# A change to a kernel

A Trainium2 kernel in Tile for eight cores. Each change is traced through the code before it is run; then its result is given, and at the end why.

## The inputs

From the reference program:

~~~python
D_MODEL = 1024
BATCH = 1
SEQ = 1024
DEPTH = 2
GRID_W = 64
CTX_LEN = 256
N_MIXERS = 2
N_HEADS = 16
HEAD_DIM = D_MODEL // N_HEADS
N_DIRS = 2
DECAY_LORA = 64
AAA_LORA = 64
MV_LORA = 32
GATE_LORA = 128
FOURIER_GROUPS = 4
MLP_HIDDEN = 4 * D_MODEL
N_MOD = 6
RMS_EPS = 1e-6
LNX_EPS = 64e-5
L2_EPS = 1e-24
kernel_name = 'hybrid_rwkv7_fnet_adaln_block'
_drawn_inputs = setup_float32
def setup_float32(seed: int = 0) -> dict:
    key = jax.random.key(0)
    ks = iter(jax.random.split(key, 40))
    D = D_MODEL
    F = MLP_HIDDEN
    n_a = (DEPTH + 1) // 2
    n_b = DEPTH // 2
    n_v = n_a - 1
    def nrm(shape, s):
        return jax.random.normal(next(ks), shape, jnp.float32) * s
    def unif(shape, lo, hi):
        return jax.random.uniform(next(ks), shape, jnp.float32, minval=lo, maxval=hi)
    return {
        'x': nrm((BATCH, SEQ, D), 1.0),
        'c': nrm((BATCH, D), 1.0),
        'ctx': nrm((BATCH, CTX_LEN, D), 1.0),
        'c_ctx': nrm((D,), 1.0),
        'norm1_g': 1.0 + nrm((DEPTH, D), 0.02),
        'norm2_g': 1.0 + nrm((DEPTH, D), 0.02),
        'mod_w': nrm((DEPTH, D, N_MOD * D), 0.5 * D ** -0.5),
        'mod_b': nrm((DEPTH, N_MOD * D), 0.02),
        'mlp_w1': nrm((DEPTH, D, F), D ** -0.5),
        'mlp_w2': nrm((DEPTH, F, D), F ** -0.5),
        'rk_mu': unif((n_a, 6, D), 0.0, 1.0),
        'rk_wr': nrm((n_a, D, D), D ** -0.5),
        'rk_wk': nrm((n_a, D, D), D ** -0.5),
        'rk_wv': nrm((n_a, D, D), D ** -0.5),
        'rk_wo': nrm((n_a, D, D), D ** -0.5),
        'rk_w0': unif((n_a, N_DIRS, D), -3.0, 0.5),
        'rk_w1': nrm((n_a, N_DIRS, D, DECAY_LORA), D ** -0.5),
        'rk_w2': nrm((n_a, N_DIRS, DECAY_LORA, D), 0.5 * DECAY_LORA ** -0.5),
        'rk_a0': nrm((n_a, N_DIRS, D), 0.1),
        'rk_a1': nrm((n_a, N_DIRS, D, AAA_LORA), D ** -0.5),
        'rk_a2': nrm((n_a, N_DIRS, AAA_LORA, D), 0.5 * AAA_LORA ** -0.5),
        'rk_v0': 0.5 + nrm((n_v, D), 0.1),
        'rk_v1': nrm((n_v, D, MV_LORA), D ** -0.5),
        'rk_v2': nrm((n_v, MV_LORA, D), 0.5 * MV_LORA ** -0.5),
        'rk_g1': nrm((n_a, D, GATE_LORA), D ** -0.5),
        'rk_g2': nrm((n_a, GATE_LORA, D), GATE_LORA ** -0.5),
        'rk_kk': 0.85 + nrm((n_a, D), 0.02),
        'rk_ka': 1.0 + nrm((n_a, D), 0.02),
        'rk_rk': nrm((n_a, N_HEADS, HEAD_DIM), 0.1),
        'rk_lnx_w': 1.0 + nrm((n_a, D), 0.02),
        'rk_lnx_b': nrm((n_a, D), 0.02),
        'ft_wo': nrm((n_b, D, D), D ** -0.5),
        'final_g': 1.0 + nrm((D,), 0.02),
    }
def setup_float32(seed=0):
    import zlib
    import numpy as np
    out = dict(_drawn_inputs(seed))
    spreads = {}
    factors = {'ctx': 36.584,
     'c_ctx': 58.816,
     'norm1_g': 7.446,
     'norm2_g': 35.328,
     'rk_w1': 40.792,
     'rk_w2': 41.12,
     'rk_a0': 7.859,
     'rk_kk': 64.0,
     'rk_ka': 8.0,
     'rk_lnx_w': 64.0,
     'rk_lnx_b': 64.0,
     'final_g': 2.717,
     'rk_w0': 8.0,
     'ft_wo': 8.0}
    for name, (base, spread) in spreads.items():
        noise = np.random.default_rng([zlib.crc32(name.encode()), seed]).standard_normal(out[name].shape)
        drawn = base * np.exp(spread * noise) if base else spread * noise
        out[name] = __import__('jax').numpy.asarray(drawn.astype(out[name].dtype))
    for name, factor in factors.items():
        out[name] = (out[name] * factor).astype(out[name].dtype)
    return out
def setup_inputs():
    return {k: jnp.asarray(v).astype(jnp.bfloat16) for k, v in setup_float32(0).items()}
~~~

## The kernel

This version passes the check below. Parts that the changes do not touch are left out, as marked.

~~~python
import math
import ml_dtypes
import numpy as np
from concourse import bass, mybir
from concourse.kernels.custom_comms.mesh import (
    tile_mesh_allgather_device,
    tile_mesh_alltoall_device,
)
AF = mybir.ActivationFunctionType
ALU = mybir.AluOpType
BF = mybir.dt.bfloat16
F32 = mybir.dt.float32
PSUM = bass.MemoryType.PSUM
ALL = [list(range(8))]
C8 = ("core_a", "core_b", "hbm")
CDEC = math.exp(-0.5)
NF = 6
def input_shard_spec():
    return {
        "rk_w0": (None, None, C8),
        "rk_w2": (None, None, None, C8),
        "rk_a0": (None, None, C8),
# ... lines 23 to 30 left out
def _b16(a):
    return np.ascontiguousarray(a.astype(ml_dtypes.bfloat16))
def _consts():
# ... lines 34 to 68 left out
    cl = np.cos(ang) / 32
    sl = np.sin(ang) / 32
    m = np.arange(256)
    ang = 2 * np.pi * np.outer(m, m) / 256
    cs = np.concatenate([np.cos(ang), np.sin(ang)], 1) / 16
    return _b16(packed), off, o, _b16(rs), _b16(cl), _b16(sl), _b16(cs)
def kernel(tc, ins, outs):
    nc = tc.nc
    te, ve, sc, gp, sp = nc.tensor, nc.vector, nc.scalar, nc.gpsimd, nc.sync
    packed, coff, cw, rsn, cln, sln, csn = _consts()
    d_const = nc.inline_tensor(packed, name="c_packed")
# ... lines 80 to 87 left out
    def bc(ap, axis, n):
        u = ap.unsqueeze(axis)
        shape = list(u.shape)
        shape[axis] = n
        return u.to_broadcast(shape)
    with tc.manual_schedule(engines={mybir.EngineType.SP}), tc.sbuf_pool(
        name="per", bufs=1, reuse_waits="tile"
    ) as per, tc.psum_pool(name="ppj", bufs=1) as ppj, tc.psum_pool(name="pps", bufs=5) as pps, tc.psum_pool(
        name="ppc", bufs=2
    ) as ppc:
        def ps(name, dt=F32, shape=None, pool=None):
            return (pool or pps).tile(shape or [128, 512], dt, name=name, tag="ps")
        K = per.tile([128, cw], BF, name="K")
        ident = K[:, 0:128]
        junk = ppj.tile([128, 512], F32, name="junk")
        def cst(k):
            o, w = coff[k]
            return K[:, o : o + w]
        def warm(rhs, n):
            for _ in range(n):
                te.matmul(junk[:], ident, rhs, start=True, stop=True)
        def wtile(i, name, pool=None):
            return (pool or per).tile([128, 8, 1024], BF, name=name, tag=f"w1q{i}")
        c2 = per.tile([128, 2, 8], BF, name="c2")
        xown = per.tile([128, 1024], BF, name="xown")
        modL0 = per.tile([128, 32], F32, name="modL0")
        modL1 = per.tile([128, 48], F32, name="modL1")
        att = per.tile([128, 1024], BF, name="att")
        mhalf = per.tile([128, 1], F32, name="mhalf")
        s2 = per.tile([128, 2, 8], BF, name="s2")
        rwa = per.tile([128, 82], BF, name="rwa")
        rwb = per.tile([128, 19], BF, name="rwb")
        ms2 = per.tile([128, 10], F32, name="ms2")
        mr2 = per.tile([128, 8, 10], F32, name="mr2")
        mw2 = per.tile([128, 8, 1024], BF, name="mw2", tag="woB")
# ... lines 123 to 125 left out
        rT = wkp.tile([128, 1024], BF, name="rT")
        kT = wkp.tile([128, 1280], BF, name="kT")
        vT = wkp.tile([128, 1280], BF, name="vT")
        gT = wkp.tile([128, 1024], BF, name="gT")
        lr = wkp.tile([128, 8, 448], BF, name="lr")
        KK = wkp.tile([128, 1280], BF, name="KK")
        ksq = wkp.tile([128, 1280], BF, name="ksq")
        krf = wkp.tile([128, 20], F32, name="krf")
        krh = wkp.tile([128, 20], BF, name="krh")
        u = [wkp.tile([128, 1280], F32, name=f"u{d}") for d in range(2)]
        ic = [wkp.tile([128, 1280], BF, name=f"ic{d}") for d in range(2)]
        prmf = wkp.tile([128, 9], F32, name="prmf")
        prmh = wkp.tile([128, 4], F32, name="prmh")
        w2l = wkp.tile([128, 2, 128], BF, name="w2l")
        a2l = wkp.tile([128, 2, 128], BF, name="a2l")
        g2l = wkp.tile([128, 128], BF, name="g2l")
        rsm = wkp.tile([128, 512], BF, name="rsm")
        mw3 = wkp.tile([128, 8, 256], BF, name="mw3")
        p1_cm = tc.sbuf_pool(name="ph1", bufs=1, reuse_waits="tile")
        p1 = p1_cm.__enter__()
        wq.append(p1.tile([128, 8, 1024], BF, name="wp2"))
        sg = p1.tile([128, 16], F32, name="sg")
        mw1 = p1.tile([128, 8, 256], BF, name="mw1")
        mk = p1.tile([128, 4], F32, name="mk")
        xh = p1.tile([128, 1024], BF, name="xh")
        xc = p1.tile([128, 1024], BF, name="xc")
        ra = p1.tile([82, 128], BF, name="ra")
        rb = p1.tile([19, 128], BF, name="rb")
# ... lines 154 to 156 left out
        H = (slice(0, 64), slice(64, 128))
        kp = lambda ap: ap.rearrange("l (k p) -> (l k) p", p=128)
        sc.dma_start(out=c2[:, 0, :], in_=ins["c"][0, :].rearrange("(p k) -> p k", k=8))
        sc.dma_start(out=c2[:, 1, :], in_=ins["c_ctx"][:].rearrange("(p k) -> p k", k=8))
        sc.dma_start(out=ident, in_=d_const[:, 0:128])
        sc.dma_start(out=ra[0:48], in_=kp(ins["rk_mu"][0]))
        sc.dma_start(out=ra[48:64], in_=kp(ins["norm1_g"][:]))
        sc.dma_start(out=ra[64:80], in_=kp(ins["norm2_g"][:]))
# ... lines 165 to 167 left out
        sp.dma_start(out=ra[80:82], in_=ins["mod_b"][0, bass.ds(pid * 256, 256)].rearrange("(j p) -> j p", p=128))
        sp.dma_start(out=xown[:], in_=ins["x"][0, bass.ds(pid * 128, 128), :])
        gp.memset(xc[:], 0.0)
        gp.memset(mhalf[:], -0.5)
        sp.dma_start(out=xh[0:64], in_=ins["x"][0, bass.ds((pid * 128 + 960) % 1024, 64), :])
        sp.dma_start(out=xh[64:128], in_=ins["x"][0, bass.ds((pid * 128 + 128) % 1024, 64), :])
        sp.dma_start(out=xc[0:32], in_=ins["ctx"][0, bass.ds(pid * 32, 32), :])
        sp.dma_start(out=xc[32:33], in_=ins["ctx"][0, bass.ds((pid * 32 + 255) % 256, 1), :])
        sp.dma_start(out=xc[33:34], in_=ins["ctx"][0, bass.ds((pid * 32 + 32) % 256, 1), :])
        sp.dma_start(out=mk[:], in_=d_mk[bass.ds(pid, 1), :].partition_broadcast(128))
        def wload(i, q):
            sp.dma_start(
                out=wq[i][:, :, 512 * q : 512 * q + 512],
                in_=ins["rk_w" + "kvr"[i]][0, :, 512 * q : 512 * q + 512].rearrange("(k p) n -> p k n", p=128),
            )
        wload(0, 0)
        sc.activation(sg[:], c2[:].rearrange("p a b -> p (a b)"), AF.Tanh, scale=0.5)
        ve.tensor_scalar(sg[:], sg[:], 0.5, 0.5, ALU.mult, ALU.add)
        ve.tensor_tensor(s2[:].rearrange("p a b -> p (a b)"), sg[:], c2[:].rearrange("p a b -> p (a b)"), ALU.mult)
        pm = ps("pm")
# ... lines 188 to 203 left out
        ms1 = p1.tile([128, 4], F32, name="ms1")
        mr1 = p1.tile([128, 8, 4], F32, name="mr1")
        ve.tensor_tensor(
            ms1[:].rearrange("p (j c) -> p j c", c=2),
            pm[:, 0:4].rearrange("p (j c) -> p j c", c=2),
            bc(rwa[:, 80:82], 2, 2),
            ALU.add,
        )
        ss = p1.tile([128, 3], F32, name="ss")
        rst = p1.tile([128, 3], F32, name="rst")
        jk = [p1.tile([128, 1024], BF, name=f"jk{i}") for i in range(2)]
        sc.activation(jk[1][:], xown[:], AF.Square, accum_out=ss[:, 0:1])
        ve.scalar_tensor_tensor(jk[0][:], xh[:], 1.0, xh[:], ALU.mult, ALU.mult, accum_out=ss[:, 1:2])
        sc.activation(jk[1][:], xc[:], AF.Square, accum_out=ss[:, 2:3])
        ve.tensor_scalar(ss[:], ss[:], 1.0 / 1024, 1e-6, ALU.mult, ALU.add)
        tile_mesh_allgather_device(tc, mr1[:], ms1[:], "R p f -> S p R f", replica_groups=ALL)
        gp.tensor_tensor(rst[:], ss[:], mhalf[:].to_broadcast([128, 3]), ALU.pow)
        gp.memset(w2l[:], 0.0)
        gp.memset(a2l[:], 0.0)
        muB = p1.tile([128, 6, 8, 160], BF, name="muB")
        order = ["k", "w", "a", "g", "v", "r"]
        def mu_bc(n):
            sc.activation(muB[:, order.index(n)], bc(mu[:, muix[n], :], 2, 160), AF.Copy)
        for n in "kw":
            mu_bc(n)
        dgs = [p1.tile([128, 128], BF, name=f"dgs{i}") for i in range(3)]
# ... lines 230 to 233 left out
        def mm(o, a, b):
            te.matmul(o, a, b, start=True, stop=True)
# ... lines 236 to 241 left out
        G = p1.tile([128, 8, 2], F32, name="G")
        SH = p1.tile([128, 8, 2], F32, name="SH")
        g2f = p1.tile([128, 8, 2], F32, name="g2f")
        ve.tensor_copy(g2f[:], bc(g1c, 2, 2))
        ve.scalar_tensor_tensor(
# ... lines 247 to 249 left out
            g2f[:].rearrange("p (r j) c -> p r (j c)", j=2),
            ALU.add,
            ALU.mult,
        )
# ... lines 254 to 257 left out
        for n in ("w", "a", "g"):
            raw[n] = p1.tile([128, 8, 128], BF, name="raw" + n)
# ... lines 260 to 267 left out
        h = p1.tile([128, 8, 160], BF, name="h")
        sh = p1.tile([128, 8, 160], BF, name="sh")
        hx = p1.tile([128, 8, 34], BF, name="hx")
        hh = p1.tile([128, 4, 64], BF, name="hh")
        gp.memset(sh[:, 0:4, 0:128], 0.0)
        for k in range(8):
            sc.activation(
                h[:, k, 0:128],
                ptl[k // 4][:, 128 * (k % 4) : 128 * (k % 4) + 128],
                AF.Identity,
                bias=SH[:, k, 0:1],
                scale=G[:, k, 0:1],
            )
        pc3 = ptc[:, 0:512].rearrange("p (k t) -> p k t", t=64)[:, :, 0:34]
        ve.tensor_tensor(hx[:], pc3, bc(G[:, :, 1], 2, 34), ALU.mult)
        ve.tensor_tensor(hx[:], hx[:], bc(SH[:, :, 1], 2, 34), ALU.add)
        ph3_ = pth[:, 0:512].rearrange("p (k t) -> p k t", t=128)
        ve.tensor_tensor(hh[:, 0:2], ph3_[:, 0:2, 0:64], bc(G[:, 4:6, 0], 2, 64), ALU.mult)
        ve.tensor_tensor(hh[:, 2:4], ph3_[:, 2:4, 64:128], bc(G[:, 6:8, 0], 2, 64), ALU.mult)
        ve.tensor_tensor(hh[:], hh[:], bc(SH[:, 4:8, 0], 2, 64), ALU.add)
        ve.tensor_copy(h[:, :, 128:160], hx[:, :, 0:32])
        ve.tensor_scalar(sh[:, 4:6, 0:64], hh[:, 0:2], mk[:, 0:1], None, ALU.mult)
# ... lines 290 to 304 left out
        df = p1.tile([128, 8, 160], BF, name="df")
# ... lines 306 to 309 left out
        for n in order:
            t = p1.tile([128, 8, 160], BF, name="xs" + n)
            ve.tensor_tensor(t[:], df[:], muB[:, order.index(n)], ALU.mult)
            ve.tensor_tensor(t[:], t[:], h[:], ALU.add)
            xs[n] = t
        wload(1, 0)
        sp.dma_start(out=rb[0:2], in_=ins["rk_w0"][0])
        sp.dma_start(out=rb[2:4], in_=ins["rk_a0"][0])
        for j, n in enumerate(["rk_kk", "rk_ka", None, "rk_lnx_w", "rk_lnx_b"]):
            if n:
                sp.dma_start(out=rb[4 + j : 5 + j], in_=ins[n][:])
        wload(1, 1)
        sp.dma_start(out=rb[6:7], in_=ins["rk_rk"][:].rearrange("l h d -> l (h d)"))
# ... lines 323 to 325 left out
        sp.dma_start(out=rb[13:19], in_=ins["mod_b"][1, bass.ds(pid * 768, 768)].rearrange("(j p) -> j p", p=128))
        sp.dma_start(out=K[:, 128:cw], in_=d_const[:, 128:cw])
# ... lines 328 to 331 left out
        sp.dma_start(out=g2l[:], in_=ins["rk_g2"][0])
        sp.dma_start(out=rsm[:], in_=d_rs[:])
        ls = p1.tile([128, 448], BF, name="ls")
        sctx = p1.tile([128, 8, 2, 32], BF, name="sctx")
        rctx = wkp.tile([128, 8, 2, 32], BF, name="rctx")
        arrivals = [kT[:, 256:1280], lr[:], rctx[:], vT[:, 256:1280], rT[:]]
        cc_cm = tc.collective(replica_groups=ALL, shared_outs=arrivals, sems=5)
        cc = cc_cm.__enter__()
        def exchange(i, out, in_, **pattern):
            inc = cc.remote_dma_broadcast_einops(out, in_, remote_sem=cc.sems[i], **pattern)
            cc.wait_inc(cc.sems[i], inc, acquire=[arrivals[i]])
        A2A, AG = "R P S F -> S P R F", "R P F -> S P R F"
        def lora():
            for n, f, o, w in (("w", AF.Tanh, 0, 160), ("a", AF.Copy, 160, 160), ("g", AF.Tanh, 320, 128)):
# ... lines 346 to 348 left out
                if n == "g":
                    gs = p1.tile([128, 128], F32, name="gs")
                    sc.activation(gs[:], pl[:, 0:w], f, scale=0.5)
                    ve.tensor_scalar(ls[:, o : o + w], gs[:], 0.5, 0.5, ALU.mult, ALU.add)
                else:
                    sc.activation(ls[:, o : o + w], pl[:, 0:w], f)
            exchange(1, lr[:], ls[:], repeat=AG)
            gp.tensor_copy(wq[2][0:1, 0, 512:513], ls[0:1, 447:448])
            wload(2, 1)
        def key_norm(blk):
# ... lines 359 to 361 left out
            o, w = blks[blk]
            sl, t0, t1 = slice(o, o + w), o // 128, (o + w) // 128
            cl = slice(2 * t0, 2 * t1)
            ve.tensor_scalar(KK[:, sl], kT[:, sl], prmf[:, 4:5], None, ALU.mult)
            ve.tensor_tensor(ksq[:, sl], KK[:, sl], KK[:, sl], ALU.mult)
            yield
            p = ps("pss", pool=ppc)
            for t in range(t0, t1):
                te.matmul(p[:, 2 * t : 2 * t + 2], ksq[:, 128 * t : 128 * t + 128], hsel, start=True, stop=True)
            ve.tensor_scalar(krf[:, cl], p[:, cl], 1.0, 1e-24, ALU.mult, ALU.max)
            gp.tensor_tensor(krh[:, cl], krf[:, cl], mhalf[:].to_broadcast([128, 2 * (t1 - t0)]), ALU.pow)
            yield
            p = ps("prs", pool=ppc)
            for t in range(t0, t1):
                for i, hh in enumerate(H):
                    te.matmul(
                        p[hh, 128 * (t - t0) : 128 * (t - t0) + 128],
# ... lines 379 to 382 left out
                    )
            ve.tensor_tensor(KK[:, sl], KK[:, sl], p[:, 0:w], ALU.mult)
        def lrv(base, blk):
            if blk == 0:
                return lr[:, :, base + 128 : base + 160]
            return lr[:, 4 * blk - 4 : 4 * blk, base : base + 128]
        def sig(blk, d):
# ... lines 390 to 400 left out
            uv = u[d][:, o : o + w]
            ve.tensor_tensor_scan(uv, rsm[:, 0:w], uv, 0.0, ALU.mult, ALU.add)
        norm0 = key_norm(0)
        norms = [key_norm(1), key_norm(2)]
        ms_cm = tc.manual_schedule(engines={mybir.EngineType.PE, mybir.EngineType.Pool})
        ms_cm.__enter__()
        for i, (n, dst) in enumerate((("k", kT[:, 256:1280]), ("v", vT[:, 256:1280]), ("r", rT[:]))):
            st = p1.tile([128, 8, 128], BF, name="st" + n)
# ... lines 409 to 466 left out
        omka = p2.tile([128, 1], F32, name="omka")
        ve.tensor_scalar(omka[:], prmf[:, 5:6], -1.0, 1.0, ALU.mult, ALU.add)
        AR = [p2.tile([128, 20, 3, 64], BF, name=f"ar{d}") for d in range(2)]
        BT = [p2.tile([128, 20, 64], BF, name=f"bt{d}") for d in range(2)]
        KT = [p2.tile([128, 20, 64], BF, name=f"kt{d}") for d in range(2)]
        DD = [p2.tile([128, 20], F32, name=f"dd{d}") for d in range(2)]
        Vt = p2.tile([128, 20, 64], BF, name="Vt")
        S = [p2.tile([128, 21, 64], BF, name=f"S{d}") for d in range(2)]
        KS = p2.tile([128, 1024], BF, name="KS")
        yb = p2.tile([128, 1024], F32, name="yb")
        bo64 = p2.tile([128, 128], BF, name="bo64")
        ve.tensor_scalar(bo64[:], bones, 1.0 / 64, None, ALU.mult)
        for d in range(2):
            gp.memset(S[d][:, 20, :], 0.0)
        for d in range(2):
            gp.tensor_copy(AR[d][:, :, 2, :], bc(i64, 1, 20))
        c3 = lambda t: t.rearrange("p (c t) -> p c t", t=64)
        def rstd_bc(src, n, scale, eps, op):
# ... lines 485 to 488 left out
            rf = ptm.tile([128, 8], F32, name="rf")
            rh = ptm.tile([128, 8], BF, name="rh")
            ve.tensor_scalar(rf[:, 0 : 2 * n], p[:, 0 : 2 * n], scale, eps, ALU.mult, op)
            gp.tensor_tensor(rh[:, 0 : 2 * n], rf[:, 0 : 2 * n], mhalf[:].to_broadcast([128, 2 * n]), ALU.pow)
            yield
            p = ps("prs")
            for t in range(n):
                for i, hh in enumerate(H):
                    te.matmul(
                        p[hh, 128 * t : 128 * t + 128],
# ... lines 499 to 504 left out
        def late_loads():
            yield
            gp.tensor_copy(mw2[0:1, 0, 0:1], rT[0:1, 0:1])
            sp.dma_start(
                out=mw2[:, :, 0:512],
# ... lines 510 to 534 left out
        def late_loads():
            yield
            gp.tensor_copy(mw2[0:1, 0, 0:1], rT[0:1, 0:1])
            sp.dma_start(
                out=mw2[:, :, 0:512],
# ... lines 540 to 549 left out
        cdec = p2.tile([128, 2], F32, name="cdec")
        for i in range(2):
            ve.tensor_scalar(cdec[:, i : i + 1], ic[0][:, 1279:1280], 0.0, (2 * i - 1) * CDEC, ALU.mult, ALU.add)
        def prep(blk, d):
            o, w = blks[blk]
            c0, n = o // 64, w // 64
            xm = ptm.tile([128, 8, 66], BF, name="xm")
            xp = ptm.tile([128, 8, 66], BF, name="xp")
            cv = c3(u[d][:, o : o + w])
            gp.memset(xm[:, :, 0:2], 1.0)
            gp.memset(xp[:, :, 0:2], 1.0)
            sc.activation(xm[:, 0:n, 2:66], cv, AF.Exp, scale=cdec[:, 0:1])
            sc.activation(xp[:, 0:n, 2:66], cv, AF.Exp, scale=cdec[:, 1:2])
            sc.activation(DD[d][:, c0 : c0 + n], cv[:, :, 63], AF.Exp, scale=cdec[:, 0:1])
            kd = ptm.tile([128, 512], BF, name="kd")
            bi = ptm.tile([128, 512], BF, name="bi")
            icv = ic[d][:, o : o + w]
            ve.tensor_scalar(kd[:, 0:w], icv, prmf[:, 5:6], omka[:], ALU.mult, ALU.add)
            ve.tensor_tensor(kd[:, 0:w], kd[:, 0:w], kT[:, o : o + w], ALU.mult)
            yield
            (gp if blk else ve).tensor_tensor(bi[:, 0:w], KK[:, o : o + w], icv, ALU.mult)
            I, E = slice(2, 66), slice(1, 65)
            if d == 0:
                xa, xr, xb = xm[:, 0:n, E], xm[:, 0:n, I], xp[:, 0:n, I]
            else:
                xa, xr, xb = xp[:, 0:n, I], xp[:, 0:n, E], xm[:, 0:n, E]
            ar, cs_ = AR[d], slice(c0, c0 + n)
            ve.tensor_tensor(KT[d][:, cs_, :], c3(kd[:, 0:w]), xb, ALU.mult)
            ve.tensor_tensor(ar[:, cs_, 0, :], c3(KK[:, o : o + w]), xa, ALU.mult)
            ve.tensor_tensor(BT[d][:, cs_, :], c3(bi[:, 0:w]), xb, ALU.mult)
            if blk:
                ve.tensor_tensor(ar[:, cs_, 1, :], c3(rT[:, o - 256 : o - 256 + w]), xr, ALU.mult)
                sl = slice(o - 256, o - 256 + w)
                if (blk, d) in ((1, 0), (2, 1)):
                    gp.tensor_copy(KS[:, sl], kd[:, 0:w])
                else:
                    gp.tensor_tensor(KS[:, sl], KS[:, sl], kd[:, 0:w], ALU.add)
            yield
        def gate(blk):
            o, w = blks[blk]
            p = ps("pg")
            te.matmul(
                p[:, 0:w].rearrange("p (r t) -> p r t", t=128), g2l[:], lrv(320, blk), start=True, stop=True
            )
            sc.activation(gT[:, o - 256 : o - 256 + w], p[:, 0:w], AF.Copy)
            yield
        def mod_part2():
            pm2 = ps("pm2", pool=ppc)
            for j in range(10):
                for k in range(8):
                    src = mw2[:, k, 128 * j : 128 * j + 128] if j < 8 else mw3[:, k, 128 * j - 1024 : 128 * j - 896]
                    te.matmul(pm2[:, 2 * j : 2 * j + 2], src, s2[:, :, k], start=(k == 0), stop=(k == 7))
            ve.tensor_tensor(ms2[:], pm2[:, 0:20].rearrange("p (j c) -> p j c", c=2)[:, :, 0], rwb[:, 9:19], ALU.add)
            tile_mesh_allgather_device(tc, mr2[:], ms2[:], "R p f -> S p R f", replica_groups=ALL)
            yield
        def b4(ap, n=4):
            return bc(ap, 1, n)
        v4 = lambda t, w: t[:, 0 : 4 * w].rearrange("p (c t) -> p c t", t=w)
        def bd(b, d):
# ... lines 609 to 620 left out
            NL = pb.tile([128, 4, 256], BF, name="NL")
            ML = pb.tile([128, 4, 128], BF, name="ML")
            XX = pb.tile([128, 2, 4, 64], BF, name="XX", tag="XXa")
            ve.tensor_tensor(XX[:, 0], v4(pcn, 64), b4(cst(f"mcl{d}")), ALU.mult)
            ve.tensor_tensor(NL[:, :, 0:nw], v4(pa, 128)[:, :, 0:nw], b4(cst(f"ma{d}")[:, 0:nw]), ALU.mult)
            yield
            gp.tensor_tensor(XX[:, 0], XX[:, 0], b4(i64), ALU.add)
            gp.tensor_tensor(XX[:, 1], NL[:, :, 0:64], b4(cst("bk1")), ALU.mult)
            gp.tensor_tensor(XX[:, 1], XX[:, 1], b4(i64), ALU.add)
            NIT = pb.tile([128, 4, 64], BF, name="NIT")
            gp.tensor_tensor(NIT[:], NL[:, :, 0:64], b4(i64), ALU.add)
            pbk = ps("pb")
            for c in range(4):
# ... lines 634 to 645 left out
            def level(m, XX):
                py = ps("py")
                for c in range(4):
                    for hh in H:
                        te.matmul(
                            py[hh, 64 * c : 64 * c + 64], NIT[hh, c, :], XX[hh, 0, c, :], start=True, stop=True
                        )
                Y = pb.tile([128, 4, 64], BF, name="Y")
                ve.tensor_tensor(Y[:], v4(py, 64), b4(cst(f"lv{m}")), ALU.mult)
                return Y
            def level2(m, XX, Y):
# ... lines 657 to 664 left out
                XN = pb.tile([128, 2, 4, 64], BF, name="XN", tag="XXb" if m in (2, 8, 32) else "XXa")
# ... lines 666 to 670 left out
            Y = level(2, XX)
            pt1 = ps("pt1")
            RH = pb.tile([128, 4, 128], BF, name="RH")
# ... lines 674 to 680 left out
            XX = level2(2, XX, Y)
            sc.activation(RH[:].rearrange("p c t -> p (c t)"), pt1[:], AF.Copy)
            yield
            for m in (4, 8, 16, 32):
                Y = level(m, XX)
                yield
                XX = level2(m, XX, Y)
# ... lines 688 to 692 left out
            WU = pb.tile([128, 4, 128], BF, name="WU", tag="XXa")
# ... lines 694 to 710 left out
            PR = pb.tile([128, 4, 128], BF, name="PR", tag="RH")
# ... lines 712 to 721 left out
                if d == 0:
                    src, dst = (20 if cg == 0 else cg), cg + 1
                else:
                    src, dst = (20 if cg == 3 else cg), (19 if cg == 0 else cg - 1)
                if dst > 19 or (d == 1 and cg == 4):
                    continue
                for hh in H:
                    o = pst[hh, 64 * c : 64 * c + 64]
                    te.matmul(o, NL[hh, c, 128:192], WU[hh, c, 64:128], start=True, stop=False)
                    te.matmul(o, NL[hh, c, 192:256], Vt[hh, c0 + c, :], start=False, stop=False)
                    te.matmul(o, PR[hh, c, 64:128], S[d][hh, src, :], start=False, stop=True)
                ve.tensor_scalar(
                    S[d][:, dst, :], pst[:, 64 * c : 64 * c + 64], DD[d][:, dcol[c] : dcol[c] + 1], None, ALU.mult
                )
                yield
            seq[d].pop(0)
            if not lat:
                return
            py = ps("pyo")
            for c in range(4):
                cg = c0 + c
                for hh in H:
                    o = py[hh, 64 * c : 64 * c + 64]
                    te.matmul(o, S[d][hh, cg, :], PR[hh, c, 0:64], start=True, stop=False)
                    te.matmul(o, WU[hh, c, 64:128], NL[hh, c, 64:128], start=False, stop=False)
                    te.matmul(o, Vt[hh, cg, :], ML[hh, c, 64:128], start=False, stop=True)
            sl = slice(256 * (b - 1), 256 * b)
            if b in ydone:
                ve.tensor_tensor(yb[:, sl], yb[:, sl], py[:, 0:256], ALU.add)
            else:
                sc.activation(yb[:, sl], py[:, 0:256], AF.Copy)
                ydone.add(b)
            yield
        ydone = set()
        seq = [[0, 1, 2, 3, 4], [0, 4, 3, 2, 1]]
        def readout(b):
            sl = slice(256 * (b - 1), 256 * b)
            t1 = ptm.tile([128, 512], BF, name="t1", tag="kd")[:, 0:256]
            bv = ptm.tile([128, 512], BF, name="bv", tag="bi")[:, 0:256]
            yh = ptm.tile([128, 512], BF, name="yh", tag="kk")[:, 0:256]
            yd = ptm.tile([128, 512], BF, name="yd", tag="sq")[:, 0:256]
            ysq = ptm.tile([128, 512], BF, name="ysq", tag="rs")
            ve.tensor_scalar(t1[:], KS[:, sl], prmf[:, 6:7], None, ALU.mult)
            ve.tensor_tensor(t1[:], t1[:], rT[:, sl], ALU.mult)
            ve.tensor_copy(yh[:], yb[:, sl])
            p = ps("pbo")
            te.matmul(p[:, 0:256], bones, t1[:], start=True, stop=True)
            te.matmul(p[:, 256:512], bo64[:], yh[:], start=True, stop=True)
            yield
            ve.tensor_tensor(yd[:], yh[:], p[:, 256:512], ALU.subtract)
            ve.tensor_tensor(bv[:], p[:, 0:256], vT[:, 256 * b : 256 * b + 256], ALU.mult)
            sc.activation(ysq[:, 0:256], yd[:], AF.Square)
            yield
            p = yield from rstd_bc(ysq, 2, 1.0 / 64, 64e-5, ALU.add)
            ve.tensor_tensor(yd[:], yd[:], p[:, 0:256], ALU.mult)
            ve.tensor_scalar(yd[:], yd[:], prmf[:, 7:8], prmf[:, 8:9], ALU.mult, ALU.add)
            ve.tensor_tensor(yd[:], yd[:], bv[:], ALU.add)
            ve.tensor_tensor(att[:, sl], yd[:], gT[:, sl], ALU.mult)
            yield
        T = {}
        T["k0"] = (vtrans(0), [])
        T["p00"] = (prep(0, 0), [])
        T["p01"] = (prep(0, 1), [])
        T["l"] = (late_loads(), ["k0"])
        T["p10"] = (prep(1, 0), [])
        T["k1"] = (vtrans(1), [])
        T["b00"] = (bd(0, 0), ["p00"])
        T["p21"] = (prep(2, 1), [])
        T["k2"] = (vtrans(2), [])
        T["b10"] = (bd(1, 0), ["p10"])
        T["b01"] = (bd(0, 1), ["p01"])
        T["b41"] = (bd(4, 1), ["p21"])
        T["m2"] = (mod_part2(), ["l"])
        T["p11"] = (prep(1, 1), [])
        T["p20"] = (prep(2, 0), [])
        T["b20"] = (bd(2, 0), [])
        T["b31"] = (bd(3, 1), ["p11"])
        T["g1"] = (gate(1), [])
        T["g2"] = (gate(2), [])
        T["b30"] = (bd(3, 0), ["p20"])
        T["b21"] = (bd(2, 1), ["p11"])
        T["b40"] = (bd(4, 0), [])
        T["b11"] = (bd(1, 1), [])
        T["r3"] = (readout(3), ["b31", "b30"])
        T["r2"] = (readout(2), ["b21", "b20"])
        T["r4"] = (readout(4), ["b41", "b40"])
        T["r1"] = (readout(1), ["b11", "b10"])
        todo, live, done = list(T), [], set()
        rnd, last = 0, -99
        while todo or live:
            rnd += 1
            nb = sum(n[0] == "b" for n in live)
            for n in list(todo):
                if n[0] == "b" and (nb >= NF or any(m[0] == "b" and m in todo[: todo.index(n)] for m in todo)):
                    continue
                if n[0] == "b" and rnd - last < 3:
                    continue
                if n[0] == "b":
                    last = rnd
                if n[0] in "pr" and sum(q[0] in "pr" for q in live) >= 2:
                    continue
                if any(q not in done for q in T[n][1]):
                    continue
                todo.remove(n)
                live.append(n)
                nb += n[0] == "b"
            for n in list(live):
                try:
                    next(T[n][0])
                except StopIteration:
                    live.remove(n)
                    done.add(n)
        ve.tensor_copy(modL0[:].rearrange("p (r j) -> p r j", j=4), mr2[:, :, 0:4])
        ve.tensor_copy(modL1[:].rearrange("p (r j) -> p r j", j=6), mr2[:, :, 4:10])
        for cm in (pb_cm, pt_cm, p2_cm, wk_cm):
            cm.__exit__(None, None, None)
        def load_w1(layer, q, after=None):
            t = wtile(q, f"w1_{layer}{q}", p3 if q >= 2 else None)
            if after is not None:
                gp.tensor_copy(t[0:1, 0, 0:1], after)
            sp.dma_start(
                out=t[:],
                in_=ins["mlp_w1"][layer, :, 1024 * q : 1024 * q + 1024].rearrange("(k p) n -> p k n", p=128),
            )
            return t
        def load_w2(layer, q, after=None):
            t = p3.tile([128, 8, 1024], BF, name=f"w2_{layer}{q}", tag=f"w2q{q}")
            if after is not None:
                gp.tensor_copy(t[0:1, 0, 0:1], after)
            sp.dma_start(
                out=t[:],
                in_=ins["mlp_w2"][layer, 1024 * q : 1024 * q + 1024, :].rearrange("(k p) n -> p k n", p=128),
            )
            return t
        w1 = [load_w1(0, q) for q in range(2)]
        woB = per.tile([128, 8, 1024], BF, name="woB", tag="woB")
        sp.dma_start(out=woB[:], in_=ins["rk_wo"][0].rearrange("(k p) n -> p k n", p=128))
        with tc.sbuf_pool(name="ph3", bufs=1, reuse_waits="tile") as p3:
            attr = p3.tile([128, 8, 128], BF, name="attr", tag="attr")
            x1 = p3.tile([128, 1024], F32, name="x1")
            hcl = p3.tile([128, 8, 128], BF, name="hcl")
            gaB = p3.tile([128, 4, 1024], BF, name="gaB")
            gmod = p3.tile([128, 3, 8], F32, name="gmod")
            tile_mesh_alltoall_device(
                tc, attr[:], att[:].rearrange("p (s t) -> p s t", t=128), replica_groups=ALL
            )
            warm(att[:, 512:1024], 14)
            csb = p3.tile([128, 2, 512], BF, name="csb")
            sp.dma_start(out=csb[:], in_=d_cs[:].rearrange("(j p) n -> p j n", p=128))
            clb = p3.tile([128, 8, 513], BF, name="clb")
            slb = p3.tile([128, 8, 513], BF, name="slb")
            sp.dma_start(out=clb[:], in_=d_cl[:].rearrange("(k p) n -> p k n", p=128))
            sp.dma_start(out=slb[:], in_=d_sl[:].rearrange("(k p) n -> p k n", p=128))
            fgb = p3.tile([128, 1024], BF, name="fgb")
            sp.dma_start(out=fgb[:], in_=ins["final_g"][:].partition_broadcast(128))
            w1 += [load_w1(0, q, attr[0:1, 0, 0:1]) for q in (2, 3)]
            w2 = [load_w2(0, q, attr[0:1, 0, 0:1]) for q in range(4)]
            ones = p3.tile([128, 128], BF, name="ones")
            gp.memset(ones[:], 1.0)
            gsrc = (modL0[:, 0:8], modL0[:, 24:32], modL1[:, 16:24], modL1[:, 40:48])
            for gi, gsr in enumerate(gsrc):
                for hf in range(2):
                    p = ps("pga")
                    for k in range(4):
                        dg = p3.tile([128, 128], BF, name="dg", tag=f"dg{k}")
                        ve.tensor_scalar(dg[:], ident, gsr[:, 4 * hf + k : 4 * hf + k + 1], None, ALU.mult)
                        te.matmul(p[:, 128 * k : 128 * k + 128], ones[:], dg[:], start=True, stop=True)
                    sc.activation(gaB[:, gi, 512 * hf : 512 * hf + 512], p[:], AF.Copy)
            scs = (modL0[:, 16:24], modL1[:, 8:16], modL1[:, 32:40])
            shs = (modL0[:, 8:16], modL1[:, 0:8], modL1[:, 24:32])
            for j in range(3):
                ve.scalar_tensor_tensor(gmod[:, j, :], scs[j], 1.0, gcol[j], ALU.add, ALU.mult)
            sq_ = {}
            def rstd_of(x, name):
                s_ = p3.tile([128, 3], F32, name="s_" + name)
                jk = p3.tile([128, 1024], BF, name="jk3", tag="xn")
                for hf in range(2):
                    sl = slice(512 * hf, 512 * hf + 512)
                    sc.activation(jk[:, sl], x[:, sl], AF.Square, accum_out=s_[:, hf : hf + 1])
                gp.tensor_tensor(s_[:, 2:3], s_[:, 0:1], s_[:, 1:2], ALU.add)
                gp.tensor_scalar(s_[:, 2:3], s_[:, 2:3], 1.0 / 1024, 1e-6, ALU.mult, ALU.add)
                gp.tensor_tensor(s_[:, 2:3], s_[:, 2:3], mhalf[:], ALU.pow)
                return s_[:, 2:3]
            def norm_T(x, j):
                s_ = rstd_of(x, f"n{j}")
                xn = p3.tile([128, 1024], BF, name="xn", tag="xn")
                pts = [ps("ptn", BF, [128, 1024]) for _ in range(2)]
                for hf in range(2):
                    sl = slice(512 * hf, 512 * hf + 512)
                    ve.tensor_scalar(xn[:, sl], x[:, sl], s_, None, ALU.mult)
                    for k in range(4 * hf, 4 * hf + 4):
                        te.transpose(
                            pts[k % 2][:, 128 * (k // 2) : 128 * (k // 2) + 128], xn[:, 128 * k : 128 * k + 128], ident
                        )
                for k in range(8):
                    src = pts[k % 2][:, 128 * (k // 2) : 128 * (k // 2) + 128]
                    if k % 2:
                        ve.tensor_scalar(
                            hcl[:, k, :], src, gmod[:, j, k : k + 1], shs[j][:, k : k + 1], ALU.mult, ALU.add
                        )
                    else:
                        sc.activation(
                            hcl[:, k, :], src, AF.Identity, bias=shs[j][:, k : k + 1], scale=gmod[:, j, k : k + 1]
                        )
            def residual(dst, base, lhs, w, gi, nk):
                pp = [ps("pres") for _ in range(2)]
                for k in range(nk):
                    for hf in range(2):
                        sl = slice(512 * hf, 512 * hf + 512)
                        te.matmul(pp[hf][:], lhs[:, k, :], w[k // 8][:, k % 8, sl], start=(k == 0), stop=(k == nk - 1))
                for hf in range(2):
                    sl = slice(512 * hf, 512 * hf + 512)
                    tm = p3.tile([128, 512], F32, name="tm", tag=f"tm{hf}")
                    ve.tensor_tensor(tm[:], pp[hf][:], gaB[:, gi, sl], ALU.mult)
                    ve.tensor_tensor(dst[:, sl], tm[:], base[:, sl], ALU.add)
            def mlp(x, j, gi, w1, w2):
                norm_T(x, j)
                hid = p3.tile([128, 32, 128], BF, name="hid", tag="hid")
                for q in range(8):
                    p = ps("pmh")
                    for m in range(4):
                        hb = 4 * q + m
                        for k in range(8):
                            te.matmul(
                                p[:, 128 * m : 128 * m + 128],
                                w1[hb // 8][:, k, 128 * (hb % 8) : 128 * (hb % 8) + 128],
                                hcl[:, k, :],
                                start=(k == 0),
                                stop=(k == 7),
                            )
                    rl = p3.tile([128, 512], BF, name="rl", tag=f"rl{q % 2}")
                    sc.activation(rl[:], p[:], AF.Relu)
                    ve.tensor_tensor(
                        hid[:, 4 * q : 4 * q + 4, :].rearrange("p a t -> p (a t)"), rl[:], rl[:], ALU.mult
                    )
                residual(x, x, hid, w2, gi, 32)
                return hid
            residual(x1, xown, attr, [woB], 0, 8)
            warm(attr[:, 0:4, :].rearrange("p a b -> p (a b)"), 16)
            fwo = per.tile([128, 8, 1024], BF, name="fwo", tag="woB")
            sp.dma_start(out=fwo[:], in_=ins["ft_wo"][0].rearrange("(k p) n -> p k n", p=128))
            hid0 = mlp(x1, 0, 1, w1, w2)
            w1 = [load_w1(1, q) for q in range(2)]
            warm(hid0[:, 28:32, :].rearrange("p a b -> p (a b)"), 16)
            zz = p3.tile([128, 2, 8, 2, 128], BF, name="zz", tag="hid")
            zr, zs = zz[:, 0], zz[:, 1]
            norm_T(x1, 1)
            for g in range(4):
                p = ps("pcd")
                for j in range(2):
                    te.matmul(p[:], hcl[:, 2 * g + j, :], csb[:, j, :], start=(j == 0), stop=(j == 1))
                src = p[:].rearrange("p (c s n) -> p s c n", c=2, s=2)
                if g % 2:
                    ve.tensor_copy(zs[:, 2 * g : 2 * g + 2, :, :], src)
                else:
                    sc.activation(zs[:, 2 * g : 2 * g + 2, :, :], src, AF.Copy)
            tile_mesh_alltoall_device(
                tc,
                zr.rearrange("p r c n -> p r (c n)"),
                zs.rearrange("p r c n -> p r (c n)"),
                replica_groups=ALL,
            )
            warm(zs[:, 6:8, :, :].rearrange("p a b c -> p (a b c)"), 16)
            w1.append(load_w1(1, 2, zr[0:1, 0, 0, 0:1]))
            fs = p3.tile([128, 1024], BF, name="fs", tag="xn")
            ev = p3.tile([128, 513], F32, name="ev", tag="ev")
            pe_, po_ = ps("pe_"), ps("po_")
            pn = ps("pn")
            for r in range(8):
                te.matmul(pe_[:], zr[:, r, 0, :], clb[:, r, 0:512], start=(r == 0), stop=(r == 7))
            for r in range(8):
                te.matmul(pn[:, 0:1], zr[:, r, 0, :], clb[:, r, 512:513], start=(r == 0), stop=(r == 7))
            for r in range(8):
                te.matmul(po_[:], zr[:, r, 1, :], slb[:, r, 0:512], start=(r == 0), stop=(r == 7))
            sc.activation(ev[:, 0:512], pe_[:], AF.Copy)
            sc.activation(fs[:, 512:513], pn[:, 0:1], AF.Copy)
            ve.tensor_tensor(fs[:, 0:512], ev[:, 0:512], po_[:], ALU.subtract)
            ve.tensor_tensor(fs[:, 1023:512:-1], ev[:, 1:512], po_[:, 1:512], ALU.add)
            fr2 = p3.tile([128, 8, 128], BF, name="fr2", tag="attr")
            warm(fs[:, 0:512], 14)
            tile_mesh_alltoall_device(tc, fr2[:], fs[:].rearrange("p (s t) -> p s t", t=128), replica_groups=ALL)
            w1.append(load_w1(1, 3, fr2[0:1, 0, 0:1]))
            w2 = [load_w2(1, q, fr2[0:1, 0, 0:1]) for q in range(4)]
            residual(x1, x1, fr2, [fwo], 2, 8)
            warm(fr2[:, 0:4, :].rearrange("p a b -> p (a b)"), 16)
            mlp(x1, 2, 3, w1, w2)
            s_ = rstd_of(x1, "f")
            xo = p3.tile([128, 1024], BF, name="xo", tag="hid")
            ve.scalar_tensor_tensor(xo[:], x1[:], s_, fgb[:], ALU.mult, ALU.mult)
            xa = p3.tile([128, 8, 1024], BF, name="xa", tag="w2q0")
            tile_mesh_allgather_device(tc, xa[:], xo[:], "R p f -> S p R f", replica_groups=ALL)
            sp.dma_start(out=outs[0][0].rearrange("(r p) d -> p r d", p=128), in_=xa[:])
~~~

## The check

Each version is built for the chip and then run in the instruction-level simulator with its race detector on. The run must end, and the outputs must be finite and agree with the reference within bounds. A version can fail by a data race, a semaphore race, a deadlock, NaN or inf, wrong values, a read of memory that it has not written, or a refusal by the build. The simulator fills memory that was never written with NaN and refuses most reads of bytes that still belong to an earlier tile. Tile gives a tile its slot at its first write; tiles of one tag take their slots in the order in which the code first writes them, while other ready work may be reordered; a deadlock over slots is found when the kernel is built.

## Change 1, to the kernel above

~~~diff
--- before.py
+++ after.py
@@ -879,7 +879,8 @@
             ones = p3.tile([128, 128], BF, name="ones")
             gp.memset(ones[:], 1.0)
             gsrc = (modL0[:, 0:8], modL0[:, 24:32], modL1[:, 16:24], modL1[:, 40:48])
-            for gi, gsr in enumerate(gsrc):
+            def gate_bc(gi):
+                gsr = gsrc[gi]
                 for hf in range(2):
                     p = ps("pga")
                     for k in range(4):
@@ -887,6 +888,7 @@
                         ve.tensor_scalar(dg[:], ident, gsr[:, 4 * hf + k : 4 * hf + k + 1], None, ALU.mult)
                         te.matmul(p[:, 128 * k : 128 * k + 128], ones[:], dg[:], start=True, stop=True)
                     sc.activation(gaB[:, gi, 512 * hf : 512 * hf + 512], p[:], AF.Copy)
+            gate_bc(0)
             scs = (modL0[:, 16:24], modL1[:, 8:16], modL1[:, 32:40])
             shs = (modL0[:, 8:16], modL1[:, 0:8], modL1[:, 24:32])
             for j in range(3):
@@ -898,9 +900,8 @@
                 for hf in range(2):
                     sl = slice(512 * hf, 512 * hf + 512)
                     sc.activation(jk[:, sl], x[:, sl], AF.Square, accum_out=s_[:, hf : hf + 1])
-                gp.tensor_tensor(s_[:, 2:3], s_[:, 0:1], s_[:, 1:2], ALU.add)
-                gp.tensor_scalar(s_[:, 2:3], s_[:, 2:3], 1.0 / 1024, 1e-6, ALU.mult, ALU.add)
-                gp.tensor_tensor(s_[:, 2:3], s_[:, 2:3], mhalf[:], ALU.pow)
+                gp.tensor_scalar(s_[:, 0:1], s_[:, 0:1], 1024e-6, None, ALU.add)
+                gp.tensor_scalar(s_[:, 2:3], s_[:, 1:2], s_[:, 0:1], -0.5, ALU.add, ALU.pow)
                 return s_[:, 2:3]
             def norm_T(x, j):
                 s_ = rstd_of(x, f"n{j}")
@@ -908,7 +909,7 @@
                 pts = [ps("ptn", BF, [128, 1024]) for _ in range(2)]
                 for hf in range(2):
                     sl = slice(512 * hf, 512 * hf + 512)
-                    ve.tensor_scalar(xn[:, sl], x[:, sl], s_, None, ALU.mult)
+                    ve.tensor_scalar(xn[:, sl], x[:, sl], s_, 32.0, ALU.mult, ALU.mult)
                     for k in range(4 * hf, 4 * hf + 4):
                         te.transpose(
                             pts[k % 2][:, 128 * (k // 2) : 128 * (k // 2) + 128], xn[:, 128 * k : 128 * k + 128], ident
@@ -925,10 +926,11 @@
                         )
             def residual(dst, base, lhs, w, gi, nk):
                 pp = [ps("pres") for _ in range(2)]
-                for k in range(nk):
-                    for hf in range(2):
-                        sl = slice(512 * hf, 512 * hf + 512)
-                        te.matmul(pp[hf][:], lhs[:, k, :], w[k // 8][:, k % 8, sl], start=(k == 0), stop=(k == nk - 1))
+                steps = [(k, hf) for k in range(nk - 8) for hf in range(2)]
+                steps += [(k, hf) for hf in range(2) for k in range(nk - 8, nk)]
+                for k, hf in steps:
+                    sl = slice(512 * hf, 512 * hf + 512)
+                    te.matmul(pp[hf][:], lhs[:, k, :], w[k // 8][:, k % 8, sl], start=(k == 0), stop=(k == nk - 1))
                 for hf in range(2):
                     sl = slice(512 * hf, 512 * hf + 512)
                     tm = p3.tile([128, 512], F32, name="tm", tag=f"tm{hf}")
@@ -957,6 +959,8 @@
                 residual(x, x, hid, w2, gi, 32)
                 return hid
             residual(x1, xown, attr, [woB], 0, 8)
+            for gi in range(1, 4):
+                gate_bc(gi)
             warm(attr[:, 0:4, :].rearrange("p a b -> p (a b)"), 16)
             fwo = per.tile([128, 8, 1024], BF, name="fwo", tag="woB")
             sp.dma_start(out=fwo[:], in_=ins["ft_wo"][0].rearrange("(k p) n -> p k n", p=128))
@@ -1005,9 +1009,18 @@
             residual(x1, x1, fr2, [fwo], 2, 8)
             warm(fr2[:, 0:4, :].rearrange("p a b -> p (a b)"), 16)
             mlp(x1, 2, 3, w1, w2)
+            xg = p3.tile([128, 1024], F32, name="xg", tag="w2q2")
+            xo = p3.tile([128, 1024], BF, name="xo", tag="hid")
+            xa = p3.tile([128, 2, 8, 512], BF, name="xa", tag="w2q0")
             s_ = rstd_of(x1, "f")
-            xo = p3.tile([128, 1024], BF, name="xo", tag="hid")
-            ve.scalar_tensor_tensor(xo[:], x1[:], s_, fgb[:], ALU.mult, ALU.mult)
-            xa = p3.tile([128, 8, 1024], BF, name="xa", tag="w2q0")
-            tile_mesh_allgather_device(tc, xa[:], xo[:], "R p f -> S p R f", replica_groups=ALL)
-            sp.dma_start(out=outs[0][0].rearrange("(r p) d -> p r d", p=128), in_=xa[:])
+            halves = [slice(0, 512), slice(512, 1024)]
+            for sl in halves:
+                ve.scalar_tensor_tensor(xg[:, sl], x1[:, sl], 32.0, fgb[:, sl], ALU.mult, ALU.mult)
+            sc.activation(xo[:, halves[0]], xg[:, halves[0]], AF.Identity, scale=s_)
+            ve.tensor_scalar(xo[:, halves[1]], xg[:, halves[1]], s_, None, ALU.mult)
+            with tc.collective(replica_groups=ALL, shared_outs=[xa[:, 0], xa[:, 1]], sems=2) as cf:
+                for i, sl in enumerate(halves):
+                    inc = cf.remote_dma_broadcast_einops(xa[:, i], xo[:, sl], remote_sem=cf.sems[i], repeat=AG)
+                    cf.wait_inc(cf.sems[i], inc, acquire=[xa[:, i]])
+            for i, sl in enumerate(halves):
+                sp.dma_start(out=outs[0][0][:, sl].rearrange("(r p) d -> p r d", p=128), in_=xa[:, i])
~~~

### Trace

1. The hunks, in order.
 - a: the gate broadcast loop becomes `gate_bc(gi)`, called for 0; it touches `gaB`, tags `dg0` to `dg3` and PSUM tag `ps`.
 - b: `rstd_of` replaces three Pool instructions by two `gp.tensor_scalar` on `s_`.
 - c: `norm_T` multiplies by a second scalar, 32.0.
 - d: `residual` reorders the matmuls into two `pres` banks.
 - e: `gate_bc(1..3)` runs after the first `residual`.
 - f: the tail gains `xg` (tag `w2q2`) and a split `xo` (tag `hid`), reshapes `xa` (tag `w2q0`), and uses a collective with two semaphores and two output DMAs.

2. Arithmetic of b and c. Let a and b be the half-row sums of squares in columns 0 and 1. The first instruction makes column 0 equal a + 0.001024. The second takes column 1 as input, adds the per-partition scalar in column 0 and raises the sum to -0.5. That gives (a + b + 1024e-6)^-0.5, which is (1024·(mean + 1e-6))^-0.5, or the old rstd divided by 32. In `norm_T`, `s_, 32.0, ALU.mult, ALU.mult` restores the factor. The other user is the tail, where `xg` holds x1·32·fgb and is then multiplied by `s_`. Every consumer therefore has the factor exactly once. The base of the power is positive, so no NaN arises there.

3. Operands and ordering of b. Is an in-place write followed by a Pool read of the same column unordered? The Trainium skill's GPSIMD page warns that consecutive Pool instructions are no barrier between Q7 cores when one reads partitions that another core wrote. Here each partition reads only its own value, so one core writes and reads it; `s_` is also a tracked tile. Both columns come from ScalarE `accum_out`, and the reads depend on them. The operands are SBUF fp32, `[128,1]` for input and scalar, so Pool touches no PSUM. `ALU.pow` on Pool already appears in the `tensor_tensor` form, and a pointer scalar beside an immediate has the same shape as the VectorE use `prmf[:, 5:6], omka[:]`. The skill does not say that Pool refuses this pair; a small doubt about the builder is left.

4. Hunk d by numbers. With `nk = 8`, `range(0)` is empty. The list is (0,0)…(7,0), (0,1)…(7,1); bank `pp[0]` starts at k=0 and stops at k=7, then `pp[1]` does the same. With `nk = 32`, k from 0 to 23 alternates halves, 48 steps; then k=24…31 for half 0 and k=24…31 for half 1. Each bank still receives all 32 k values once, its k=0 first with `start` and its k=31 last with `stop`. The halves are separate `ps` tiles, one 2 KiB bank each, so one `start` cannot clear the other's bits. `w[k // 8][:, k % 8, sl]` keeps indices 0..3 and 0..7. VectorE reads `pp[0]` while TensorE fills `pp[1]`: different banks, so no collision.

5. Hunks a and e. Who writes `gaB` before each read? `residual(x1, xown, attr, [woB], 0, 8)` reads `gaB[:, 0]`, written by `gate_bc(0)` earlier. The first `mlp` reads index 1, the Fourier residual 2, the last `mlp` 3; all are written by the loop placed before `fwo`. `gsrc` captures `modL0` and `modL1`, filled by copies before ph3 and not rewritten in printed lines. `ones` is written before the first call and `p3` remains open.

6. Slots for e. Does the later call sequence starve tag `ps` with five buffers? The first residual holds two `pres` tiles, whose readers need only `gaB[:, 0]` and `xown`, both available. Each `pga` tile is filled by four matmuls and drained by one ScalarE copy; nothing in it waits on a later `ps` tile. The `dg` tiles recycle in code order, each after its matmul. No circular wait forms, including with PE in program order.

7. Tail tags. `w2q2` held `w2_12`, last read at k=16..23 of the final residual; `xg` is first written after x1 in program order and needs that x1. `hid` held the last `hid`, fully read by the same matmuls before x1 is final. `w2q0` held `w2_10`, read at k=0..7. Names are declared before writes, but a slot is taken at the first write, so moving the `tile()` calls is harmless. `xg` takes 4096 bytes in a 16384-byte slot; `xa` is 2·8·512·2 = 16384 bytes as before. Space does not grow there.

8. Tail computation. VectorE writes `xg[:, 0:512]` then `xg[:, 512:1024]`, reading `x1` and `fgb`, both loaded or computed. ScalarE writes `xo` half 0 with `scale=s_`, an fp32 `[128,1]` pointer as `cdec` was; VectorE writes half 1. Every column of `xo` is written before its send.

9. The collective. Shapes: the source is `xo[:, sl]` [128,512], the destination `xa[:, i]` [128,8,512], the pattern `AG`. The earlier `exchange(1, lr[:], ls[:], repeat=AG)` has [128,448] into [128,8,448], the same form. `AG` is defined in the enclosing function and not rebound in printed lines. Could increments mix? Trip 0 uses `cf.sems[0]`, trip 1 `cf.sems[1]`, each waited for its own `inc`; no wait can be filled by the other half.

10. Could a peer write `xa` while this core still reads `w2_10`? `shared_outs=[xa[:, 0], xa[:, 1]]` declares both destination regions at entry, as `arrivals` did for the fresh tile `rctx`, so readiness is tied to the slot's release. The two regions are disjoint 8192-byte ranges. `acquire=[xa[:, i]]` builds a new access pattern rather than passing the listed object; the printed lines do not show how it is matched, and the region is identical.

11. Output. `outs[0][0][:, sl]` is [1024,512], viewed as [128,8,512]; `xa[:, i]` agrees, with row r·128+p from rank r. Both SP DMAs read acquired bytes and write disjoint columns, so all 1024 columns are covered.

12. Weighing. The arithmetic balances, each PSUM group remains whole, and the moved gates precede their reads. The riskiest new access is the remote write into `xa` over the old `w2q0` slot; `shared_outs` and `cf.wait_inc(cf.sems[i], inc, acquire=[xa[:, i]])` close it. The residual doubt is a builder refusal over two shared regions of one tile or over the Pool scalar form. The forecast is a pass.

Verdict before the run: it passes the check (chance of passing: 80 in 100).

### Result

The version was refused by the build.

~~~text
AssertionError: tensor_scalar on nc.gpsimd: op0=add and op1=pow must each be one of bypass, add, subtract, mult, max, min, is_equal, is_gt, is_ge, is_le, is_lt, the Pool engine's TENSOR_SCALAR op set (neuron-cc: NCC_IXCG966 "Instruction engine check failed (Pool)"; a bit-vector op pair is a Vector-engine-only form there, NCC_IBIR766). not_equal and the bit-vector ops run on nc.vector.tensor_scalar; divide, pow, mod and abs_max on neither engine's tensor_scalar
~~~

## Trying a fix

The build stops at a `tensor_scalar` on `nc.gpsimd` with op0=add and op1=pow. Only one printed line has that pair: `gp.tensor_scalar(s_[:, 2:3], s_[:, 1:2], s_[:, 0:1], -0.5, ALU.add, ALU.pow)` in `rstd_of`, which change 1 added. The message puts pow outside the Pool engine's `tensor_scalar` set and adds that neither engine's `tensor_scalar` has it, so moving the line to VectorE does not help. Step 3 took the `tensor_tensor` use of `ALU.pow` as support for this other form and doubted only the scalar pair. A repair can give (a + b + 1024e-6)^-0.5 with an add-only `tensor_scalar` and a power by `tensor_tensor` against `mhalf`, which holds -0.5 and is already used so. Both adds fit one instruction, so Pool still runs two instead of the former three. The other printed Pool `tensor_scalar` line only adds and is absorbed; no other printed line has the slip.

~~~diff
--- before.py
+++ after.py
@@ -901,6 +901,6 @@
                     sl = slice(512 * hf, 512 * hf + 512)
                     sc.activation(jk[:, sl], x[:, sl], AF.Square, accum_out=s_[:, hf : hf + 1])
-                gp.tensor_scalar(s_[:, 0:1], s_[:, 0:1], 1024e-6, None, ALU.add)
-                gp.tensor_scalar(s_[:, 2:3], s_[:, 1:2], s_[:, 0:1], -0.5, ALU.add, ALU.pow)
+                gp.tensor_scalar(s_[:, 2:3], s_[:, 1:2], s_[:, 0:1], 1024e-6, ALU.add, ALU.add)
+                gp.tensor_tensor(s_[:, 2:3], s_[:, 2:3], mhalf[:], ALU.pow)
                 return s_[:, 2:3]
             def norm_T(x, j):
~~~

Both ops of the remaining Pool `tensor_scalar` are add, which the message allows, and the power has the form that the passing kernel used with `mhalf`. The result is still the old rstd over 32, so the factors of 32.0 stay right. No tile or byte is added. The pointer scalar beside an immediate on Pool is untried here. The split collective over two regions of `xa`, not reached before, is the larger risk. Chance of passing: 80 in 100.

The patched version passed the check.

The run confirms that the listed ops now suffice, that Pool takes a pointer scalar beside an immediate in `tensor_scalar`, and that the split collective passes; the patched version was not run on a chip. The patch cures the fault for the check. It gives up the early add on column 0: both Pool instructions now need both sums. Keeping that add, then two `tensor_tensor` lines, would be another mend, at three instructions.

## Why change 1 failed

The rule comes from the message: each op of a `tensor_scalar` on `nc.gpsimd` must be in the set listed for that form, whatever the engine accepts in another form. Before the change, `rstd_of` kept to it: its `tensor_scalar` held only `ALU.mult` and `ALU.add`, and the power stood in a `tensor_tensor` against `mhalf`, filled by `gp.memset(mhalf[:], -0.5)`.

On a chip. The build refuses this version, so no program exists and nothing reaches a chip.

The trace in hindsight. Step 3 went wrong. It took the `tensor_tensor` power as a precedent, though that is another instruction form, and the VectorE use `prmf[:, 5:6], omka[:]`, whose ops are `ALU.mult, ALU.add` on another engine. Nor does the second have the shape that step 3 gave it: both operands are per-partition tiles, so no immediate stands beside a pointer scalar there. The step also leaned on having found no refusal of the form, which is no evidence that it is allowed. Its doubt was about the pairing of scalars, and the patched version keeps that pairing and passes; the op was the fault.

The printed code held a sign: every printed power before the change is a `gp.tensor_tensor` against `mhalf`, even where a `tensor_scalar` had just run, as in `gp.tensor_scalar(s_[:, 2:3], s_[:, 2:3], 1.0 / 1024, 1e-6, ALU.mult, ALU.add)`. A tile holding only -0.5 is kept for that.

Step 6 speaks of no circular wait "with PE in program order"; the printed `ms_cm` governs PE, but its exit is not printed. The arithmetic in step 2 holds: the patched version computes the same expression, with the additions in another order.

To carry over. When a change fuses an op into another instruction form, check that op against the set allowed for that form on that engine; `pow` in `tensor_tensor` on Pool does not license `pow` in `tensor_scalar`.
